# A change to a kernel

A Trainium2 kernel in Tile. Each change is traced through the code before it is run; then its result is given, and at the end why.

## The inputs

From the reference program:

~~~python
D_MODEL = 2048
BATCH = 1
SEQ = 256
DEPTH = 2
N_A_LAYERS = DEPTH // 2
N_B_LAYERS = DEPTH - N_A_LAYERS
SSM_EXPAND = 2
D_INNER = SSM_EXPAND * D_MODEL
SSM_HEAD_DIM = 64
SSM_HEADS = D_INNER // SSM_HEAD_DIM
SSM_GROUPS = 8
SSM_HEADS_PER_GROUP = SSM_HEADS // SSM_GROUPS
SSM_STATE = 128
CONV_K = 4
SSD_CHUNK = 256
CONV_DIM = D_INNER + 2 * SSM_GROUPS * SSM_STATE
A_IN_DIM = D_INNER + CONV_DIM + SSM_HEADS
GNORM_GROUPS = SSM_GROUPS
ATT_HEADS = 16
ATT_HEAD_DIM = D_MODEL // ATT_HEADS
ATT_WIDTH = ATT_HEADS * ATT_HEAD_DIM
B_IN_DIM = 2 * ATT_WIDTH
KV_DIM = 2 * ATT_WIDTH
MOBA_BLOCK = 256
MOBA_TOPK = 3
Q_CHUNK = 32
ROPE_THETA = 10000.0
EPS = 1e-5
kernel_name = "yoco_mamba2_moba_hybrid"
_drawn_inputs = setup_inputs
def setup_inputs(seed: int = 0) -> dict:
    key = jax.random.key(seed)
    ks = jax.random.split(key, 20)
    f32 = jnp.float32
    def nrm(k, shape, scale):
        return jax.random.normal(k, shape, f32) * scale
    def gain(k, shape):
        return 1.0 + 0.01 * jax.random.normal(k, shape, f32)
    dt = jnp.exp(jax.random.uniform(ks[5], (N_A_LAYERS, SSM_HEADS), f32)
                 * (math.log(0.1) - math.log(0.001)) + math.log(0.001))
    dt_bias = dt + jnp.log(-jnp.expm1(-dt))
    return {
        "x": jax.random.normal(ks[0], (BATCH, SEQ, D_MODEL), f32),
        "a_norm_g": gain(ks[1], (N_A_LAYERS, D_MODEL)),
        "a_w_in": nrm(ks[2], (N_A_LAYERS, D_MODEL, A_IN_DIM), D_MODEL ** -0.5),
        "a_conv_w": nrm(ks[3], (N_A_LAYERS, CONV_K, CONV_DIM), CONV_K ** -0.5),
        "a_conv_b": nrm(ks[4], (N_A_LAYERS, CONV_DIM), 0.01),
        "a_dt_bias": dt_bias,
        "a_A_log": jnp.log(jax.random.uniform(ks[6], (N_A_LAYERS, SSM_HEADS), f32, 1.0, 16.0)),
        "a_D": 1.0 + 0.1 * jax.random.normal(ks[7], (N_A_LAYERS, SSM_HEADS), f32),
        "a_gnorm_g": gain(ks[8], (N_A_LAYERS, D_INNER)),
        "a_w_out": nrm(ks[9], (N_A_LAYERS, D_INNER, D_MODEL), D_INNER ** -0.5),
        "kv_norm_g": gain(ks[10], (D_MODEL,)),
        "w_kv": nrm(ks[11], (D_MODEL, KV_DIM), D_MODEL ** -0.5),
        "b_norm_g": gain(ks[12], (N_B_LAYERS, D_MODEL)),
        "b_w_in": nrm(ks[13], (N_B_LAYERS, D_MODEL, B_IN_DIM), D_MODEL ** -0.5),
        "b_w_out": nrm(ks[14], (N_B_LAYERS, ATT_WIDTH, D_MODEL), ATT_WIDTH ** -0.5),
        "final_norm_g": gain(ks[15], (D_MODEL,)),
    }
def setup_inputs(seed=0):
    import zlib
    import numpy as np
    out = dict(_drawn_inputs(seed))
    spreads = {}
    factors = {'a_norm_g': 5.022,
     'a_conv_b': 5.757,
     'a_gnorm_g': 7.993,
     'kv_norm_g': 8.0,
     'b_norm_g': 8.0,
     'final_norm_g': 166.176,
     'a_D': 12.813}
    for name, (base, spread) in spreads.items():
        noise = np.random.default_rng([zlib.crc32(name.encode()), seed]).standard_normal(out[name].shape)
        drawn = base * np.exp(spread * noise) if base else spread * noise
        out[name] = __import__('jax').numpy.asarray(drawn.astype(out[name].dtype))
    for name, factor in factors.items():
        out[name] = (out[name] * factor).astype(out[name].dtype)
    return out
~~~

## The kernel

This version passes the check below. Parts that the changes do not touch are left out, as marked.

~~~python
import math
from contextlib import ExitStack
import concourse.bass as bass
import concourse.tile as tile
from concourse import mybir
from concourse._compat import with_exitstack
from concourse.masks import make_identity
F32 = mybir.dt.float32
F32R = mybir.dt.float32r
I32 = mybir.dt.int32
AF = mybir.ActivationFunctionType
OP = mybir.AluOpType
P = 128
L = 256
D = 2048
DI = 4096
CONV = 6144
NIN = 10304
G = 8
NH = 16
NEG = -1.0e30
EPS = 1e-5
RAW_BUFS = 4
HI_BUFS = 5
LOOK = 3
MAIN_BANKS = 4
LAG = 1000.0
LAG_END = 0.0
CATCH_UP = 0.3
MARGIN = 750.0
ORDER = "B0 d0 C0 x0 z0 x1 z1 x2 z2 x3 z3 B1 C1 x4 o0 z4 o1 x5 o2 z5 o3 x6 o10 z6 o11 x7 o12 z7 o13 p0 p1 p2 p3".split()
LOAD = 4700.0
WRITE = 5000.0
READ = 7000.0
CROSS = 180.0
class Slots:
    def __init__(self, pool, sizes, banks=None):
        self.pool, self.banks, self.held = pool, banks, {}
        self.shape = {t: shape for t, (shape, _) in sizes.items()}
        self.idle = {t: list(range(n)) for t, (_, n) in sizes.items()}
    def free(self, tag):
        return len(self.idle[tag])
    def make(self, tag, i):
        return self.pool.tile(self.shape[tag], F32, name=tag, tag=f"{tag}{i}", bufs=1)
    def take(self, tag):
        assert self.idle[tag], tag
        i = self.idle[tag].pop(0)
        t = self.make(tag, i)
        self.held[t.tensor.name, t.offset] = tag, i
        if self.banks is not None:
            self.banks.add(t.tensor.name)
        return t
    def give(self, key):
        tag, i = self.held.pop(key)
        self.idle[tag].append(i)
class Parts(Slots):
    def __init__(self, pool, tag, place, shape, n):
        super().__init__(pool, {tag: (shape, n)})
        self.place, self.n, self.tile = place, n, None
    def make(self, tag, i):
        if self.tile is None:
            rows, *cols = self.shape[tag]
            self.tile = self.pool.tile([rows, self.n, *cols], F32, name=tag, tag=self.place)
        return self.tile[:, i]
class Clock:
    def __init__(self):
        self.writes, self.reads, self.last, self.banks = {}, {}, 0.0, set()
    def part(self, a):
        if a.tensor.name in self.banks:
            return a.tensor.name, 0, 0
        row = a.ap[0][0]
        first = a.offset % row if row else a.offset
        return a.tensor.name, first, first + sum(step * (n - 1) for step, n in a.ap[1:])
    def after(self, log, part, engine):
        name, lo, hi = part
        return max([end + (engine.latency if by is engine else CROSS) for x, y, end, by in log.get(name, ())
                    if x <= hi and y >= lo], default=0.0)
    def put(self, log, part, end, engine):
        name, lo, hi = part
        log[name] = [e for e in log.get(name, ()) if e[0] < lo or e[1] > hi][-7:] + [(lo, hi, end, engine)]
class Paced:
    def __init__(self, clock, engine, cost, latency):
        self.clock, self.engine, self.cost, self.latency, self.ns = clock, engine, cost, latency, 0.0
    def __getattr__(self, name):
        call = getattr(self.engine, name)
        def run(out, *args, **kw):
            c = self.clock
            ins = [c.part(a) for a in (*args, *kw.values()) if isinstance(a, bass.AP)]
            to = c.part(out)
            start = max([self.ns, c.after(c.writes, to, self), c.after(c.reads, to, self)]
                        + [c.after(c.writes, i, self) for i in ins])
            self.ns = c.last = start + self.cost(name, out, args, kw)
            c.put(c.writes, to, self.ns, self)
            for i in ins:
                c.put(c.reads, i, self.ns, self)
            return call(out, *args, **kw)
        return run
class Side:
    def __init__(self, clock, engines, lag):
        self.gens, self.clock, self.engines, self.lag = [], clock, engines, lag
    def add(self, gen, ready=None):
        self.gens.append([gen, ready, self.clock.last])
    def advance(self, entry):
        gen, ready, _ = entry
        if ready is not None and not ready():
            return 0
        before = [e.ns for e in self.engines]
        at = 0.0
# ... lines 109 to 116 left out
    def some(self, most):
        PE = self.engines[0]
        for entry in list(self.gens):
            if most <= 0 or any(e.ns > PE.ns + self.lag() for e in self.engines):
                return
            if entry[2] <= PE.ns - MARGIN:
                most -= self.advance(entry)
    def step(self):
        return sum([self.advance(entry) for entry in list(self.gens)])
@with_exitstack
def trunk_kernel(ctx: ExitStack, tc: tile.TileContext, x, a_norm_g, a_w_in, a_conv_w, a_conv_b,
# ... lines 128 to 131 left out
    def is_ap(v):
        return isinstance(v, bass.AP)
    def pe_cost(name, out, args, kw):
        n = math.prod(out.shape[1:])
        if name == "transpose":
            return n / 1.2
        if kw["rhs"].dtype == F32R:
            return n / 2.4 + 13.5
        return 4 * n / 2.4 * (0.56 if out.shape[0] == 64 else 1.02)
    def act_cost(name, out, args, kw):
        fixed = 50.0 if args[0].tensor.name in clock.banks else 93.0
        return math.prod(out.shape[1:]) / 1.2 + fixed + 94.0 * sum(
            is_ap(kw.get(k)) for k in ("scale", "bias", "accum_out"))
    def dve_cost(name, out, args, kw):
        n = max(math.prod(a.shape[1:]) for a in (out, *filter(is_ap, args)))
        scalars = {"tensor_scalar": args[1:3], "scalar_tensor_tensor": args[1:2]}.get(name, ())
        return n / 0.96 + 69.0 + 60.0 * sum(map(is_ap, scalars))
    PE = Paced(clock, nc.tensor, pe_cost, 0.0)
    ACT = Paced(clock, nc.scalar, act_cost, 143.0)
    DVE = Paced(clock, nc.vector, dve_cost, 127.0)
    POOL, SP = nc.gpsimd, nc.sync
    def dram(t, offset, ap):
        return bass.AP(tensor=t.tensor, offset=t.offset + offset, ap=ap)
    const = ctx.enter_context(tc.tile_pool(name="const", bufs=1))
    big = ctx.enter_context(tc.tile_pool(name="big", bufs=1))
    wts = ctx.enter_context(tc.tile_pool(name="wts", bufs=RAW_BUFS))
    hbm = ctx.enter_context(tc.tile_pool(name="hbm", bufs=1, space=bass.MemoryType.DRAM))
    psum = ctx.enter_context(tc.tile_pool(name="psum", bufs=1, space=bass.MemoryType.PSUM))
    scratch = ExitStack()
    work = scratch.enter_context(tc.tile_pool(name="ssd", bufs=2, reuse_waits="tile"))
    S = [Slots(work, {"T": ([P, 512], 2), "u": ([P, 4, L], 1), "xs": ([P, 4, L], 3), "xd": ([P, 2, 512], 1),
                      "cb": ([P, 384], 4), "em": ([P, 2, 384], 2), "z": ([P, 1024], 1), "yt": ([P, 4, L], 2)})]
    banks = Slots(psum, {"s": ([P, 512], 8 - MAIN_BANKS)}, clock.banks)
    spare = Parts(big, "U", "y5", [P, 1024], 2)
    B = {}
    ctx.enter_context(tc.manual_schedule())
    left = [0.0]
    side = Side(clock, [PE, ACT, DVE], lambda: min(LAG, LAG_END + CATCH_UP * (left[0] - PE.ns)))
    def of(tag):
        return next(s for s in (banks, S[0], spare) if tag in s.shape)
    def can(*tags):
        return lambda: all(of(t).free(t) > 0 for t in tags)
    def take(tag):
        return of(tag).take(tag)
    freed = []
    def give(*tiles):
        for t in tiles:
            key = t.tensor.name, t.offset
            freed.append((next(s for s in (banks, S[0], spare) if key in s.held), key, clock.last))
    def settle(until):
        for f in [f for f in freed if f[2] <= until]:
            f[0].give(f[1])
            freed.remove(f)
    def force(until):
        settle(math.inf)
        while not until():
            assert side.step(), "side work waits for itself"
            settle(math.inf)
    def some(most):
        settle(PE.ns - MARGIN)
        side.some(most)
    def copied(t, begin=0.0, issue=700.0):
        copies[0] = max(PE.ns, copies[0], begin) + issue
        clock.put(clock.writes, clock.part(t), copies[0] + READ, POOL)
        return copies[0] + READ
    def make_room(tag):
        force(can(tag))
    blocks = []
    def block(w, ncols, col, ks, operand, form, evac, key):
        blocks.append(dict(w=w, ncols=ncols, col=col, ks=ks, operand=operand, form=form, evac=evac, key=key))
    units = []
    def lay_out():
        for b in blocks:
            ks = b["ks"][::16 if b["form"] == "dt" else 2]
            if b["form"] == "rows":
                units.extend([(b, k, None) for k in ks[:3]] + [(b, k, j) for j in (0, 1) for k in ks[3:]])
            else:
                units.extend((b, k, None) for k in ks)
        def late(first, n, m):
            i = next(i for i, u in enumerate(units) if u[0] is first)
            p, q = units[i:i + n], units[i + n:i + 2 * n]
            units[i:i + 2 * n] = p[:n - m] + q[:n - m] + p[n - m:] + q[n - m:]
        late(blocks[n_out], 8, 2)
        late(blocks[n_fin], 8, 2)
    RAW, HI, LO = {}, {}, {}
    loads, copies, ended = [0.0], [0.0], {}
    def load(u):
        if u >= len(units) or units[u][2] == 1:
            return
        b, k, _ = units[u]
        if b["form"] == "dt":
            t = wts.tile([P, 16, 64], F32, name="raw_dt", tag="raw")
            src = dram(b["w"], b["col"], [[b["ncols"], P], [P * b["ncols"], 16], [1, 64]])
        else:
            t = wts.tile([P, 2, 512], F32, name="raw", tag="raw")
            src = dram(b["w"], k * P * b["ncols"] + b["col"], [[b["ncols"], P], [P * b["ncols"], 2], [1, 512]])
        SP.dma_start(t, src)
        RAW[u] = t
        loads[0] = max(loads[0] + 1200.0, DVE.ns)
        clock.put(clock.writes, clock.part(t), loads[0] + LOAD, SP)
    def split(u):
        b, k, j = units[u]
        if j == 1:
            HI[u], LO[u] = HI.pop(("kept", k)), LO.pop(("kept", k))
            return lambda: None
        t = RAW.pop(u)
        shape = [P, 16, 64] if b["form"] == "dt" else [P, 2, 512]
        hi = wts.tile(shape, F32R, name="hi", tag="hi", bufs=HI_BUFS)
        lo = wts.tile(shape, F32R, name="lo", tag="lo", bufs=HI_BUFS)
        HI[u], LO[u] = hi, lo
        if j == 0:
            HI["kept", k], LO["kept", k] = hi, lo
        ACT.ns = max(ACT.ns, ended.get(u - HI_BUFS, 0.0))
        ACT.activation(hi, t, AF.Copy)
        return lambda: DVE.tensor_sub(lo, t, hi.bitcast(F32))
    accs = {}
    def bank(name):
        t = psum.tile([P, 512], F32, name=name, tag="mm", bufs=MAIN_BANKS)
        clock.banks.add(t.tensor.name)
        return t
    def products(u):
        b, k, row = units[u]
        acc = accs.setdefault(id(b), {})
        hi, lo, k0, k1 = HI.pop(u), LO.pop(u), b["ks"][0], b["ks"][-1]
        last = k + 1 == k1
        if b["form"] == "dt":
            ps = bank("ps_dt")
            for i in range(16):
                for w, n in ((hi, 2 * L), (lo, L)):
                    PE.matmul(ps[0:64, :n], lhsT=w[:, i, :], rhs=b["operand"](i)[:, :n],
                              start=i == 0 and w is hi, stop=i == 15 and w is lo)
            b["evac"](ps[0:64, :])
            some(4)
            return
        rows = (0, 1) if row is None else (row,)
        for j in rows:
            if k == k0:
                acc[j] = bank("ps")
            for i in range(2):
                xo = b["operand"](k + i)
                first, end = k + i == k0, k + i == k1
                xh, xl = xo[:, j * P:(j + 1) * P], xo[:, L + j * P:L + (j + 1) * P]
                PE.matmul(acc[j], lhsT=xh, rhs=hi[:, i, :], start=first, stop=False)
                PE.matmul(acc[j], lhsT=xh, rhs=lo[:, i, :], start=False, stop=False)
                PE.matmul(acc[j], lhsT=xl, rhs=hi[:, i, :], start=False, stop=end)
                if not end:
                    some(2)
            if last:
                b["evac"](acc[j], j)
            if u < 8:
                next(prep, None)
            some(2)
    def halves(ps):
        t = take("T")[:ps.shape[0], :L]
        ACT.activation(t, ps[:, L:2 * L], AF.Copy)
        S[0].give((t.tensor.name, t.offset))
        return ps[:, :L], t
    turned = [0]
    def turn(ps, t):
        if t == 0:
            make_room("U")
            st["U"] = take("U")
            turned[0] += 1
            st["D"] = hbm.tile([L, 512], F32, name="turned", tag=f"D{turned[0] % 2}")
        make_room("T")
        T, U, D = take("T"), st["U"], st["D"]
        DVE.transpose(T.rearrange("p (q j l) -> p q j l", q=4, j=4), ps.rearrange("p (j q l) -> p q j l", q=4, j=4))
        SP.dma_start(D[t * P:(t + 1) * P, :], T)
        written = DVE.ns + WRITE
        freed.append((S[0], (T.tensor.name, T.offset), written))
        if t:
            for q in range(4):
                src = bass.AP(tensor=D.tensor, offset=D.offset + q * P, ap=[[512, 32], [32 * 512, 8], [1, P]])
                POOL.dma_start(U[32 * q:32 * q + 32].rearrange("p (b c) -> p b c", b=8), src)
            return U, copied(U, written, 4 * 600.0)
        return U, None
    def by_channel(U):
        return U.rearrange("p (b j l) -> p j b l", b=8, j=4)
    def in_32s(a):
        return a.rearrange("p j (b l) -> p j b l", l=32)
    ga = const.tile([16, P], F32, name="ga")
    SP.dma_start(ga, dram(a_norm_g, 0, [[P, 16], [1, P]]))
    xl = [big.tile([P, D], F32, name=f"xl{t}", tag=f"y{4 + t}") for t in range(2)]
    xv = x[0].rearrange("(t p) d -> p t d", p=P)
    for h in range(4):
        for t in range(2):
            SP.dma_start(xl[t][:, h * 512:(h + 1) * 512], xv[:, t, h * 512:(h + 1) * 512])
    ident = const.tile([P, P], F32, name="ident")
    make_identity(nc, ident)
    em = take("em")
    vec = em[:112, 1, :P]
    row = 0
    for src, n in ((a_conv_b, 48), (a_gnorm_g, 32), (kv_norm_g, 16), (b_norm_g, 16)):
        POOL.dma_start(vec[row:row + n, :], dram(src, 0, [[P, n], [1, P]]))
        row += n
    cwr = em[:, 0, :256].rearrange("p (a b) -> p a b", a=2)[:96]
    POOL.dma_start(cwr, dram(a_conv_w, 0, [[P, 96], [96 * P, 2], [1, P]]))
    dta = const.tile([64, 2], F32, name="dta")
    POOL.dma_start(dta[:, 0:1], dram(a_dt_bias, 0, [[1, 64], [1, 1]]))
    POOL.dma_start(dta[:, 1:2], dram(a_A_log, 0, [[1, 64], [1, 1]]))
    dr = const.tile([32, 2], F32, name="dr")
    POOL.dma_start(dr, dram(a_D, 0, [[2, 32], [1, 2]]))
    tri = const.tile([P, 384], F32, name="tri", tag="c0")
    POOL.memset(tri, 1.0)
# ... lines 336 to 343 left out
        DVE.tensor_scalar(y.bitcast(I32), v.bitcast(I32), 1, None, op0=OP.logical_shift_right)
# ... lines 345 to 350 left out
        for _ in range(3):
# ... lines 352 to 360 left out
    def root(t, count):
        v, h, y, a = (t[:, i, :] for i in range(4))
        DVE.tensor_scalar(v, v, 1.0 / count, EPS, op0=OP.mult, op1=OP.add)
        ACT.activation(h, v, AF.Sqrt)
        DVE.reciprocal(y, h)
        DVE.tensor_mul(a, y, y)
        DVE.tensor_mul(a, a, v)
        DVE.tensor_scalar(a, a, -0.5, 1.5, op0=OP.mult, op1=OP.add)
        DVE.tensor_mul(y, y, a)
    ones = const.tile([P, 2], F32, name="ones")
    DVE.memset(ones[:, 0:1], 1.0)
    ACT.activation(ones[:, 1:2], ones[:, 0:1], AF.Sqrt)
    g_a = const.tile([P, 16], F32, name="g_a")
    pa = take("s")
    PE.transpose(pa[:, :16], ga, ident[:16, :16])
    ACT.activation(g_a, pa[:, :16], AF.Copy)
    banks.give((pa.tensor.name, pa.offset))
    ss = const.tile([P, 2, 4], F32, name="ss")
    early = big.tile([P, 2, 1024], F32, name="early", tag="y6")
    for h in range(4):
        ACT.activation(early[:, 0, :512], xl[0][:, h * 512:(h + 1) * 512], AF.Square, accum_out=ss[:, 0, h:h + 1])
        v = xl[1][:, h * 512:(h + 1) * 512]
        DVE.scalar_tensor_tensor(early[:, 1, :512], v, 1.0, v, op0=OP.mult, op1=OP.mult, accum_out=ss[:, 1, h:h + 1])
    nt = const.tile([P, 4, 2], F32, name="nt0")
    DVE.tensor_reduce(nt[:, 0, :], ss, axis=mybir.AxisListType.X, op=OP.add)
    r0 = nt[:, 2, :]
    def first_norm():
        root(nt, D)
    gv = const.tile([P, 112], F32, name="gv")
    cbias = const.tile([P, 48], F32, name="cbias")
    g_gn, g_kv, g_b = gv[:, 48:80], gv[:, 80:96], gv[:, 96:112]
    dw = em[:32, 1, P:2 * P].rearrange("p (a b) -> p a b", a=2)
    Dv = const.tile([P, 32], F32, name="Dv")
    cw = const.tile([P, 192], F32, name="cw")
    negA = const.tile([64, 1], F32, name="negA")
    def parameters():
        p = take("s")
        PE.transpose(p[:, 0:32], dw.rearrange("p a b -> p (a b)"), ident[:32, :32])
        PE.transpose(p[:, 128:224], cwr[:, 0, :], ident[:96, :96])
        PE.transpose(p[:, 224:320], cwr[:, 1, :], ident[:96, :96])
        PE.transpose(p[:, 320:432], vec, ident[:112, :112])
        ACT.activation(Dv, p[:, 0:32], AF.Copy)
        ACT.activation(cw, p[:, 128:320], AF.Copy, scale=0.5)
        ACT.activation(gv, p[:, 320:432], AF.Copy)
        give(p, em)
        DVE.tensor_scalar(cbias, gv[:, 0:48], 0.5, None, op0=OP.mult)
        ACT.activation(negA, dta[:, 1:2], AF.Exp)
        DVE.tensor_scalar(negA, negA, -1.0, None, op0=OP.mult)
    def operand(dst, v, gain):
        ACT.activation(dst[:, :L], v, AF.Copy, scale=gain)
        DVE.scalar_tensor_tensor(dst[:, L:], v, gain, dst[:, :L].bitcast(F32), op0=OP.mult, op1=OP.subtract)
    def operands(dst, v, n=L):
        ACT.activation(dst[:, :, :n], v, AF.Copy)
        DVE.tensor_sub(dst[:, :, n:], v, dst[:, :, :n].bitcast(F32))
    hT = big.tile([P, 16, 2 * L], F32R, name="hT", tag="op")
    yn = {}
    st = {}
    def normed(i):
        c = slice(i * 512, (i + 1) * 512)
        DVE.tensor_scalar(xl[0][:, c], xl[0][:, c], r0[:, 0:1], None, op0=OP.mult)
        if i == 0:
            DVE.tensor_scalar(xl[1][:, c], xl[1][:, c], r0[:, 1:2], None, op0=OP.mult)
        else:
            ACT.activation(xl[1][:, c], xl[1][:, c], AF.Copy, scale=r0[:, 1:2])
    def h_gen():
        for k in range(16):
            if k % 4 == 2 and k < 12:
                normed(k // 4 + 1)
            p = take("s")[:, :L]
            for t in range(2):
                PE.transpose(p[:, t * P:(t + 1) * P], xl[t][:, k * P:(k + 1) * P], ident)
            operand(hT[:, k, :], p, g_a[:, k:k + 1])
            st["h", k] = True
            banks.give((p.tensor.name, p.offset))
            yield
    def dt_evac(ps):
        a, t = halves(ps)
        w = big.tile([P, 5, L], F32, name="dtw", tag="y7")
        v = w[0:64, 0, :]
        DVE.scalar_tensor_tensor(v, a, dta[:, 0:1], t, op0=OP.add, op1=OP.add)
        side.add(dt_gen(w))
    def dt_gen(w):
        u, m, e, s, s2 = (w[0:64, i, :] for i in range(5))
        DVE.scalar_tensor_tensor(m, u, -1.0, u, op0=OP.mult, op1=OP.min)
        yield
        ACT.activation(e, m, AF.Exp)
        yield
        DVE.tensor_scalar(m, e, 2.0, None, op0=OP.add)
        DVE.reciprocal(s2, m)
        DVE.tensor_mul(s, e, s2)
        yield
        DVE.tensor_mul(s2, s, s)
        DVE.tensor_scalar(m, s2, 1.0 / 17, None, op0=OP.mult)
        for n in range(7, 0, -1):
            DVE.scalar_tensor_tensor(m, m, 1.0 / (2 * n + 1), s2, op0=OP.add, op1=OP.mult)
            if n % 2:
                yield
        DVE.scalar_tensor_tensor(m, m, 1.0, s, op0=OP.add, op1=OP.mult)
        DVE.tensor_scalar(e, u, 0.0, None, op0=OP.max)
        dt = s2
        DVE.scalar_tensor_tensor(dt, m, 2.0, e, op0=OP.mult, op1=OP.add)
        yield
        a, b = m, e
        DVE.tensor_scalar(b, dt, negA, None, op0=OP.mult)
        POOL.memset(u, 1.0)
        yield
        DVE.tensor_tensor_scan(a, u, b, 0.0, OP.mult, OP.add)
        yield
        AC = hbm.tile([64, L], F32, name="AC")
        POOL.dma_start(AC, a)
        st["AC"] = AC
        b = w[:, 2, :]
        DVE.tensor_copy(b[64:128, :], a)
        DVE.tensor_copy(b[0:64, :], dt)
        yield can("s")
        p = take("s")[:, :L].rearrange("p (t c) -> p t c", t=2)
        for t in range(2):
            PE.transpose(p[:, t, :], b[:, t * P:(t + 1) * P], ident)
        yield
        dal = const.tile([P, 2, P], F32, name="dal", tag="c2")
        ACT.activation(dal, p, AF.Copy)
        give(p)
        st["dal"] = dal
    def conv_gen(U, there, c, key, group=None):
        yield there
        yield can("u", "xs")
        u, v = take("u"), take("xs")
        ACT.activation(in_32s(u), by_channel(U), AF.Copy)
        give(U)
        yield
        for j in range(4):
            k = 3 * 48 + c + j
            ACT.activation(v[:, j, :], u[:, j, :], AF.Identity, bias=cbias[:, c + j:c + j + 1], scale=cw[:, k:k + 1])
        for i in (1, 2, 3):
            yield
            for j in range(4):
                k = (3 - i) * 48 + c + j
                DVE.scalar_tensor_tensor(v[:, j, i:], u[:, j, :L - i], cw[:, k:k + 1], v[:, j, i:],
                                         op0=OP.mult, op1=OP.add)
        yield
        ACT.activation(u, v, AF.Tanh)
        yield
        DVE.scalar_tensor_tensor(v, u, 1.0, v, op0=OP.add, op1=OP.mult)
        give(u)
        st[key] = v
        if group is None:
            return
        yield lambda: "dal" in st and can("xd")()
        xd = take("xd")
        for i in (0, 2):
            yield can("s")
            p = take("s").rearrange("p (t c) -> p t c", t=2)
            for e in range(2):
                for t in range(2):
                    PE.transpose(p[:, t, e * P:(e + 1) * P], v[:, i + e, t * P:(t + 1) * P], ident)
            yield
            h = 2 * (c + i)
            DVE.tensor_mul(xd[:, :, i * P:(i + 2) * P].rearrange("p t (h c) -> p t h c", h=4),
                           p.rearrange("p t (h c) -> p t h c", h=4),
                           st["dal"][:, :, h:h + 4, None].to_broadcast([P, 2, 4, 64]))
            give(p)
        st["xd", group] = xd
    def conv_evac(c, key, group=None):
        def evac(ps, t):
            U, there = turn(ps, t)
            if t:
                side.add(conv_gen(U, there, c, key, group))
        return evac
    def cb_gen(q):
        B, C = st.pop(("B", q)), st.pop(("C", q))
        for j in range(4):
            yield can("s", "cb")
            p, cb = take("s")[:, :384], take("cb")
            PE.matmul(p[:, 0:256], lhsT=B[:, j, 0:P], rhs=C[:, j, :], start=True, stop=True)
            PE.matmul(p[:, 256:384], lhsT=B[:, j, P:L], rhs=C[:, j, P:L], start=True, stop=True)
            yield
            DVE.tensor_mul(cb, p, tri)
            give(p)
            st["cb", 4 * q + j] = cb
        give(B, C)
    def c_evac(q):
        base = conv_evac(40 + 4 * q, ("C", q))
        def evac(ps, t):
            base(ps, t)
            if t:
                side.add(cb_gen(q), lambda: ("B", q) in st and ("C", q) in st)
        return evac
    def pair_gen(g, j):
        c = 4 * g + j
        E = take("em")
        AC = st["AC"]
        R = bass.AP(tensor=AC.tensor, offset=AC.offset + 2 * c * L, ap=[[0, P], [L, 2], [1, L]])
        POOL.dma_start(E[:, :, :L], R)
        yield copied(E)
        yield lambda: "dal" in st
        dal = st["dal"]
        for h in range(2):
            a = 64 + 2 * c + h
            ACT.activation(E[:, h, 256:384], E[:, h, P:L], AF.Relu, bias=dal[:, 1, a:a + 1], scale=-1.0)
            ACT.activation(E[:, h, 0:256], E[:, h, 0:256], AF.Relu, bias=dal[:, 0, a:a + 1], scale=-1.0)
        ACT.activation(E, E, AF.Exp, scale=-1.0)
        yield lambda: ("cb", g) in st
        DVE.tensor_mul(E, E, st["cb", g][:, None, :].to_broadcast([P, 2, 384]))
        yield lambda: ("xd", g) in st and can("s")() and (("y", g) in st or can("yt")())
        xd, xs = st["xd", g], st["xs", g]
        q = take("s")[:, :L]
        for h in range(2):
            PE.matmul(q[h * 64:(h + 1) * 64, :], lhsT=xd[:, 0, j * P + h * 64:j * P + (h + 1) * 64],
                      rhs=E[:, h, 0:256], start=True, stop=False)
        for h in range(2):
            PE.matmul(q[h * 64:(h + 1) * 64, P:L], lhsT=xd[:, 1, j * P + h * 64:j * P + (h + 1) * 64],
                      rhs=E[:, h, 256:384], start=False, stop=True)
        give(E)
        if ("y", g) not in st:
            st["y", g], st["n", g] = take("yt"), 0
        yield
# ... lines 577 to 580 left out
        if st["x", g] == 4:
            give(xs, xd, st["cb", g])
        yield lambda: ("z", g) in st
        z = st["z", g]
        y = y.rearrange("p (b l) -> p b l", l=32)
        DVE.scalar_tensor_tensor(y, y, 0.5, by_channel(z)[:, j], op0=OP.mult, op1=OP.mult)
        st["n", g] += 1
        if st["n", g] == 4 and g not in (1, 3):
            give(z)
    def norm_gen(g):
        y = st.pop(("y", g))
        if g > 4:
            yield lambda: ("done", "o13" if g == 7 else "o3") in st
        s = big.tile([P, 4, L], F32, name="squares", tag=f"y{g % 5}")
        ACT.activation(s, y, AF.Square)
# ... lines 596 to 600 left out
        for t in range(2):
            PE.transpose(p[:, t, :], s[:, 0, t * P:(t + 1) * P], ident)
        yield
        v = const.tile([P, 4, 2], F32, name=f"nt{g % 2}")
        DVE.tensor_reduce(v[:, 0, :], p, axis=mybir.AxisListType.X, op=OP.add)
        give(p)
        yield
# ... lines 608 to 610 left out
        R = take("s")[:, :L]
        for t in range(2):
            PE.transpose(R[:, t * P:(t + 1) * P], r[:, t:t + 1].to_broadcast([P, P]), ident)
        yield
        for j in range(4):
# ... lines 616 to 618 left out
        yn[g] = big.tile([P, 4, 2 * L], F32R, name=f"yn{g}", tag=f"y{g % 5}")
# ... lines 620 to 622 left out
        for j in range(4):
            st["yn", 4 * g + j] = True
    def z_gen(U, there, g):
        yield there
        if g in (1, 3):
            yield lambda: g == 1 or st.get(("n", 1)) == 4
            z = big.tile([P, 1024], F32, name=f"z{g}", tag="y6")
        else:
            yield can("z")
            z = take("z")
        ACT.activation(z, U, AF.Tanh, scale=0.5)
        yield
        DVE.scalar_tensor_tensor(z, z, 1.0, U, op0=OP.add, op1=OP.mult)
        give(U)
        st["z", g] = z
    def z_evac(g):
        def evac(ps, t):
            U, there = turn(ps, t)
            if t:
                side.add(z_gen(U, there, g))
        return evac
    def x_evac(g):
        base = conv_evac(4 * g, ("xs", g), g)
        def evac(ps, t):
            base(ps, t)
            if not t:
                return
            for j in range(4):
                side.add(pair_gen(g, j), lambda: "AC" in st and can("em")())
            side.add(norm_gen(g), lambda: st.get(("n", g)) == 4)
        return evac
    def h_op(k):
        return hT[:, k, :]
    def open_b():
        force(lambda: not side.gens)
        scratch.close()
        p = scratch.enter_context(tc.tile_pool(name="att", bufs=2, reuse_waits="tile"))
# ... lines 660 to 662 left out
        B["x1T"] = [p.tile([P, 8, L], F32, name=f"x1T{i}", tag=f"V{i}", bufs=1) for i in range(2)]
        cs = p.tile([P, 2, L], F32, name="cs", bufs=1)
        POOL.dma_start(cs, rope_cs)
        B["cs"] = cs
        negm = const.tile([P, L], F32, name="negm", tag="c1")
# ... lines 668 to 671 left out
    def x1_load():
        B["x1"] = [big.tile([P, D], F32, name=f"x1{t}", tag=f"y{7 - t}") for t in range(2)]
        for t in range(2):
            POOL.dma_start(B["x1"][t], xv[:, t])
        copies[0] = max(PE.ns, copies[0]) + 1200.0
        yield copies[0] + READ
        st["x1"] = True
    def x1_gen(n):
        p, x1 = B["p"], B["x1"]
        for k in range(4 * n, 4 * n + 4):
            yield can("s")
            q = take("s")[:, :L]
            for t in range(2):
                PE.transpose(q[:, t * P:(t + 1) * P], x1[t][:, k * P:(k + 1) * P], ident)
            if k < 4 * n + 2:
                t = k - 4 * n
                yield can("T")
                s = take("T")
                ACT.activation(s, x1[t][:, n * 512:(n + 1) * 512], AF.Square, accum_out=ss[:, t, n:n + 1])
                give(s)
                st["squares", n, t] = True
            yield
            operand(B["kvop"][:, k, :], q, g_kv[:, k:k + 1])
            st["kv", k] = True
            ACT.activation(B["x1T"][k // 8][:, k % 8, :], q, AF.Copy)
            give(q)
    def out_evac(n, last):
        def evac(ps, t):
            if "x1" not in st:
                force(lambda: "x1" in st)
            v = B["x1"][t][:, n * 512:(n + 1) * 512]
            DVE.tensor_add(v, ps, v)
            if t == 0 or not last:
                return
            if n == 0:
                B["kvop"] = big.tile([P, 16, 2 * L], F32R, name="kvop", tag="op")
            side.add(x1_gen(n))
            if n == 3:
                side.add(r1_gen())
                B["K"] = [big.tile([P, 8, L], F32, name=f"K{i}", tag=f"y{4 + i}") for i in range(2)]
        return evac
    def r1_gen():
        yield lambda: all(("squares", n, t) in st for n in range(4) for t in range(2))
        p = B["p"]
        r1 = p.tile([P, 4, 2], F32, name="r1", bufs=1)
        DVE.tensor_reduce(r1[:, 0, :], ss, axis=mybir.AxisListType.X, op=OP.add)
        yield
        yield from rsqrt(r1, D)
        r1 = r1[:, 2, :]
        r1h = p.tile([P, 2], F32, name="r1h", bufs=1)
        DVE.tensor_scalar(r1h, r1, 0.5, None, op0=OP.mult)
        B["r1h"] = r1h
        yield can("s")
        R = take("s")[:, :L]
        for t in range(2):
            PE.transpose(R[:, t * P:(t + 1) * P], r1[:, t:t + 1].to_broadcast([P, P]), ident)
        yield
        rB = const.tile([P, L], F32, name="rB", tag="c0")
        ACT.activation(rB, R, AF.Copy)
        give(R)
        yield
        csr = const.tile([P, 2, L], F32, name="csr", tag="c2")
        DVE.tensor_mul(csr, B["cs"], rB[:, None, :].to_broadcast([P, 2, L]))
        B["csr"] = csr
        bop = [big.tile([P, 4, 2 * L], F32R, name=f"bop{i}", tag=f"y{i}") for i in range(4)]
# ... lines 737 to 745 left out
        B["V"] = [p.tile([P, 2, 1024], F32, name=f"V{i}", tag=f"V{i}", bufs=1) for i in range(2)]
# ... lines 747 to 763 left out
    def rope(dst, u, cs):
        tmp = take("T")
        t, dst = in_32s(tmp.rearrange("p (h l) -> p h l", h=2)), in_32s(dst)
        cos, sin = (in_32s(cs[:, i:i + 1, :]).to_broadcast([P, 2, 8, 32]) for i in range(2))
        DVE.tensor_mul(t[0:64], u[64:128], sin[64:128])
        DVE.tensor_mul(t[64:128], u[0:64], sin[0:64])
        DVE.tensor_mul(dst, u, cos)
        DVE.tensor_add(dst, dst, t)
        give(tmp)
    class Half:
        def __init__(self, U, i, left):
            self.U, self.heads, self.left = U, by_channel(U)[:, 2 * i:2 * i + 2], left
        def read(self):
            self.left[0] -= 1
            if not self.left[0]:
                give(self.U)
    def two(U):
        left = [2]
        return [Half(U, i, left) for i in range(2)]
    def k_evac(n):
        def gen(half, there, h):
            yield there
            yield can("T")
            rope(B["K"][h // 8][:, h % 8:h % 8 + 2, :], half.heads, B["csr"])
            half.read()
            st["k", h] = True
        def evac(ps, t):
            U, there = turn(ps, t)
            if t:
                for i, half in enumerate(two(U)):
                    side.add(gen(half, there, 4 * n + 2 * i), lambda: "csr" in B)
        return evac
    def v_evac(n):
        def evac(ps, t):
            ACT.activation(B["V"][n // 2][:, t, n % 2 * 512:(n % 2 + 1) * 512], ps, AF.Copy,
                           scale=B["r1h"][:, t:t + 1])
            if n == 3 and t:
                B["oop"] = big.tile([P, 16, 2 * L], F32R, name="oop", tag="op")
        return evac
    scale = float(P) ** -0.5
    def att_gen(half, there, h0):
# ... lines 805 to 841 left out
        W = take("PT")
        for e in range(2):
            yield can("s")
            T = take("s")[:, :384]
            for i in range(3):
                PE.transpose(T[:, i * P:(i + 1) * P], E[:, e, i * P:(i + 1) * P], ident)
            yield
            ACT.activation(W[:, e, :], T, AF.Copy)
            give(T)
        give(E, m)
        yield can("s")
        o = take("s").rearrange("p (e l) -> p e l", e=2)
        for e in range(2):
            PE.matmul(o[:, e, :], lhsT=Vh[e][:, 0, :], rhs=W[:, e, 0:256], start=True, stop=False)
            PE.matmul(o[:, e, P:L], lhsT=Vh[e][:, 1, :], rhs=W[:, e, 256:384], start=False, stop=True)
        give(W)
        yield
        if ("z", h0) not in st:
            yield can("q")
            z = take("q")
            ACT.activation(z, o, AF.Copy)
            give(o)
            o = z
            yield lambda: ("z", h0) in st
        gate = st.pop(("z", h0))
        DVE.tensor_mul(gate.heads, in_32s(o), gate.heads)
# ... lines 868 to 870 left out
        gate.read()
        st["op", h0] = st["op", h0 + 1] = True
    def q_evac(n):
        def evac(ps, t):
            U, there = turn(ps, t)
            if t:
                for i, half in enumerate(two(U)):
                    side.add(att_gen(half, there, 4 * n + 2 * i))
        return evac
    def gate_gen(U, there, n):
        yield there
        for c in (slice(0, 512), slice(512, 1024)):
            yield can("T")
            th = take("T")
            ACT.activation(th, U[:, c], AF.Tanh, scale=0.5)
            yield
            DVE.scalar_tensor_tensor(U[:, c], th, 1.0, U[:, c], op0=OP.add, op1=OP.mult)
            give(th)
        for i, half in enumerate(two(U)):
            st["z", 4 * n + 2 * i] = half
    def zb_evac(n):
        def evac(ps, t):
            U, there = turn(ps, t)
            if t:
                side.add(gate_gen(U, there, n))
        return evac
    def b_op(k):
        return B["bop"][k // 4][:, k % 4, :]
    for n in range(4):
        block(w_kv, 2 * D, 512 * n, range(16), lambda k: B["kvop"][:, k, :], "x", k_evac(n), "kv")
    for n in range(4):
        block(w_kv, 2 * D, D + 512 * n, range(16), lambda k: B["kvop"][:, k, :], "x", v_evac(n), "kv")
    for kind, n in ("z0", "q0", "z1", "q1", "z2", "q2", "q3", "z3"):
        n = int(n)
        if kind == "q":
            block(b_w_in, 2 * D, 512 * n, range(16), b_op, "x", q_evac(n), "b")
        else:
            block(b_w_in, 2 * D, D + 512 * n, range(16), b_op, "x", zb_evac(n), "b")
    def fin_add(n, t, ps):
        v = B["x1"][t][:, n * 512:(n + 1) * 512]
        DVE.tensor_add(v, ps, v)
        make_room("T")
        s = take("T")
        ACT.activation(s, v, AF.Square, accum_out=ss[:, t, n:n + 1])
        give(s)
        return v
    def fin_evac(n):
        def evac(ps, t):
            if n == 1 and t == 0:
                ACT.activation(ones[:, 1:2], ones[:, 0:1], AF.Sqrt)
            if n == 0 and t == 0:
                B["gf"] = big.tile([P, D], F32, name="gf", tag="y0")
                POOL.dma_start(B["gf"], dram(final_norm_g, 0, [[0, P], [1, D]]))
            v = fin_add(n, t, ps)
            DVE.tensor_mul(v, v, B["gf"][:, n * 512:(n + 1) * 512])
        return evac
    def fin_part():
        p = B["p"].tile([P, 2], F32, name="part", bufs=1)
        DVE.tensor_reduce(p, ss[:, :, 0:3], axis=mybir.AxisListType.X, op=OP.add)
        B["part"] = p
    def last_evac(ps, t):
# ... lines 932 to 934 left out
        w = B["p"].tile([P, 4, 1], F32, name="sfin", bufs=2)
        DVE.tensor_add(w[:, 0, :], ss[:, t, 3:4], B["part"][:, t:t + 1])
        root(w, D)
        r = w[:, 2, :]
        o = B["x1"][t]
        for c in (0, 512):
            ACT.activation(o[:, c:c + 512], o[:, c:c + 512], AF.Copy, scale=r)
        DVE.tensor_scalar(o[:, 1024:1536], o[:, 1024:1536], r, None, op0=OP.mult)
        DVE.scalar_tensor_tensor(v, v, r, gf[:, 1536:], op0=OP.mult, op1=OP.mult)
        for c in (1024, 0, 1536, 512):
            SP.dma_start(dram(out, t * P * D + c, [[D, P], [1, 512]]), o[:, c:c + 512])
    n_fin = len(blocks)
    for n in range(4):
        block(b_w_out, D, 512 * n, range(16), lambda k: B["oop"][:, k, :], "rows" if n == 3 else "x",
              last_evac if n == 3 else fin_evac(n), "op")
    names = {id(blocks[i]): name for i, name in names.items()}
    lay_out()
    first_p = next(i for i, u in enumerate(units) if u[0] is blocks[n_out])
    for u in range(RAW_BUFS):
        load(u)
    warm = take("s")
    for h in range(4):
        PE.matmul(warm, lhsT=ident, rhs=xl[1][:, h * 512:(h + 1) * 512], start=True, stop=True)
    for i in range(2):
        PE.matmul(warm, lhsT=ident, rhs=RAW[0][:, i, :], start=True, stop=True)
    banks.give((warm.tensor.name, warm.offset))
    prep = h_gen()
    rest_of_first = split(0)
    load(RAW_BUFS)
    first_norm()
    normed(0)
    rest_of_first()
    for _ in range(3):
        next(prep)
    begun = 1
    for u in range(len(units)):
        while begun <= min(u + (1 if u < 7 else u - 5 if u < 7 + LOOK else LOOK), len(units) - 1):
            split(begun)()
            load(begun + RAW_BUFS)
            begun += 1
        if u == 2:
            DVE.tensor_copy(dw, dr[:, :, None].to_broadcast([32, 2, 64]))
        if u == 7:
            parameters()
        b, k, _ = units[u]
        need = b["key"], k + (15 if b["form"] == "dt" else 1)
        if need not in st:
            force(lambda: need in st)
        if u == first_p + 12:
            open_b()
        rest = (b["ks"][-1] + 1 - k) * (0.32e3 if b["form"] == "dt" else 1.36e3) * (0.5 if b["form"] == "rows" else 1.0)
        left[0] = PE.ns + rest
        products(u)
        ended[u] = PE.ns
        if k + 2 > b["ks"][-1]:
            st["done", names.get(id(b))] = True
    scratch.close()
_INS = ['x', 'a_norm_g', 'a_w_in', 'a_conv_w', 'a_conv_b', 'a_dt_bias', 'a_A_log', 'a_D', 'a_gnorm_g', 'a_w_out',
        'kv_norm_g', 'w_kv', 'b_norm_g', 'b_w_in', 'b_w_out', 'final_norm_g']
_OUTS = [((1, 256, 2048), 'float32')]
def _rope_table():
    import numpy as _np
    f = _np.float32
    inv = f(10000.0) ** (-_np.arange(0, 128, 2, dtype=f) / f(128))
    ang = _np.arange(256, dtype=f)[:, None] * inv[None, :]
    cos, sin = _np.cos(ang).T, _np.sin(ang).T
    return _np.ascontiguousarray(_np.stack([_np.concatenate([cos, cos]), _np.concatenate([sin, -sin])], axis=1),
                                 dtype=f)
def kernel(**inputs):
    import numpy as _np
    import concourse.bacc as _bacc
    import concourse.tile as _tile
    from concourse import mybir as _mybir
    from concourse.bass_utils import run_bass_kernel_spmd as _run
    nc = _bacc.Bacc("TRN2", target_bir_lowering=False, num_devices=1)
    arrays, args = {}, []
    named = [(name, _np.ascontiguousarray(inputs[name])) for name in _INS] + [("rope_cs", _rope_table())]
    for name, a in named:
        arrays[f"in_{name}_dram"] = a
        args.append(nc.dram_tensor(f"in_{name}_dram", a.shape, _mybir.dt.from_np(a.dtype), kind="ExternalInput").ap())
    for i, (shape, dtype) in enumerate(_OUTS):
        dt = _mybir.dt.from_np(_np.dtype(dtype))
        args.append(nc.dram_tensor(f"out_{i}_dram", shape, dt, kind="ExternalOutput").ap())
# ... lines 1018 to 1023 left out
~~~

## The check

Each version is built for the chip and then run in the instruction-level simulator with its race detector on. The run must end, and the outputs must be finite and agree with the reference within bounds. A version can fail by a data race, a semaphore race, a deadlock, NaN or inf, wrong values, a read of memory that it has not written, or a refusal by the build. The simulator fills memory that was never written with NaN and refuses most reads of bytes that still belong to an earlier tile. Tile gives a tile its slot at its first write; tiles of one tag take their slots in the order in which the code first writes them, while other ready work may be reordered; a deadlock over slots is found when the kernel is built.

## Change 1, to the kernel above

~~~diff
--- before.py
+++ after.py
@@ -225,7 +225,11 @@
         else:
             t = wts.tile([P, 2, 512], F32, name="raw", tag="raw")
             src = dram(b["w"], k * P * b["ncols"] + b["col"], [[b["ncols"], P], [P * b["ncols"], 2], [1, 512]])
-        SP.dma_start(t, src)
+        if u:
+            SP.dma_start(t, src)
+        else:
+            for i in range(2):
+                SP.dma_start(t[:, i, :], dram(b["w"], i * P * b["ncols"] + b["col"], [[b["ncols"], P], [1, 512]]))
         RAW[u] = t
         loads[0] = max(loads[0] + 1200.0, DVE.ns)
         clock.put(clock.writes, clock.part(t), loads[0] + LOAD, SP)
@@ -242,6 +246,11 @@
         if j == 0:
             HI["kept", k], LO["kept", k] = hi, lo
         ACT.ns = max(ACT.ns, ended.get(u - HI_BUFS, 0.0))
+        if not u:
+            for i in range(2):
+                ACT.activation(hi[:, i, :], t[:, i, :], AF.Copy)
+                DVE.tensor_sub(lo[:, i, :], t[:, i, :], hi[:, i, :].bitcast(F32))
+            return lambda: None
         ACT.activation(hi, t, AF.Copy)
         return lambda: DVE.tensor_sub(lo, t, hi.bitcast(F32))
     accs = {}
@@ -272,8 +281,8 @@
                 first, end = k + i == k0, k + i == k1
                 xh, xl = xo[:, j * P:(j + 1) * P], xo[:, L + j * P:L + (j + 1) * P]
                 PE.matmul(acc[j], lhsT=xh, rhs=hi[:, i, :], start=first, stop=False)
-                PE.matmul(acc[j], lhsT=xh, rhs=lo[:, i, :], start=False, stop=False)
-                PE.matmul(acc[j], lhsT=xl, rhs=hi[:, i, :], start=False, stop=end)
+                PE.matmul(acc[j], lhsT=xl, rhs=hi[:, i, :], start=False, stop=False)
+                PE.matmul(acc[j], lhsT=xh, rhs=lo[:, i, :], start=False, stop=end)
                 if not end:
                     some(2)
             if last:
@@ -287,7 +296,9 @@
         S[0].give((t.tensor.name, t.offset))
         return ps[:, :L], t
     turned = [0]
-    def turn(ps, t):
+    def turn(ps, t, rows=None):
+        if rows is not None:
+            ACT.activation(ps, ps, AF.Copy, scale=rows[:, t:t + 1])
         if t == 0:
             make_room("U")
             st["U"] = take("U")
@@ -313,9 +324,10 @@
     SP.dma_start(ga, dram(a_norm_g, 0, [[P, 16], [1, P]]))
     xl = [big.tile([P, D], F32, name=f"xl{t}", tag=f"y{4 + t}") for t in range(2)]
     xv = x[0].rearrange("(t p) d -> p t d", p=P)
-    for h in range(4):
+    def load_x(h):
         for t in range(2):
             SP.dma_start(xl[t][:, h * 512:(h + 1) * 512], xv[:, t, h * 512:(h + 1) * 512])
+    load_x(0)
     ident = const.tile([P, P], F32, name="ident")
     make_identity(nc, ident)
     em = take("em")
@@ -370,21 +382,29 @@
     ones = const.tile([P, 2], F32, name="ones")
     DVE.memset(ones[:, 0:1], 1.0)
     ACT.activation(ones[:, 1:2], ones[:, 0:1], AF.Sqrt)
+    ss = const.tile([P, 2, 4], F32, name="ss")
+    early = big.tile([P, 2, 1024], F32, name="early", tag="y6")
+    DVE.memset(early[:, 0, 512:], 1.0)
+    warm = take("s")
+    def warm_up(n):
+        for _ in range(n):
+            PE.matmul(warm, lhsT=early[:, 0, 512:512 + P], rhs=early[:, 0, 512:], start=True, stop=True)
+    warm_up(1)
     g_a = const.tile([P, 16], F32, name="g_a")
     pa = take("s")
     PE.transpose(pa[:, :16], ga, ident[:16, :16])
     ACT.activation(g_a, pa[:, :16], AF.Copy)
     banks.give((pa.tensor.name, pa.offset))
-    ss = const.tile([P, 2, 4], F32, name="ss")
-    early = big.tile([P, 2, 1024], F32, name="early", tag="y6")
-    for h in range(4):
+    warm_up(2)
+    banks.give((warm.tensor.name, warm.offset))
+    nt = const.tile([P, 4, 2], F32, name="nt0")
+    r0 = nt[:, 2, :]
+    def squares(h):
         ACT.activation(early[:, 0, :512], xl[0][:, h * 512:(h + 1) * 512], AF.Square, accum_out=ss[:, 0, h:h + 1])
         v = xl[1][:, h * 512:(h + 1) * 512]
         DVE.scalar_tensor_tensor(early[:, 1, :512], v, 1.0, v, op0=OP.mult, op1=OP.mult, accum_out=ss[:, 1, h:h + 1])
-    nt = const.tile([P, 4, 2], F32, name="nt0")
-    DVE.tensor_reduce(nt[:, 0, :], ss, axis=mybir.AxisListType.X, op=OP.add)
-    r0 = nt[:, 2, :]
     def first_norm():
+        DVE.tensor_reduce(nt[:, 0, :], ss, axis=mybir.AxisListType.X, op=OP.add)
         root(nt, D)
     gv = const.tile([P, 112], F32, name="gv")
     cbias = const.tile([P, 48], F32, name="cbias")
@@ -415,17 +435,8 @@
     hT = big.tile([P, 16, 2 * L], F32R, name="hT", tag="op")
     yn = {}
     st = {}
-    def normed(i):
-        c = slice(i * 512, (i + 1) * 512)
-        DVE.tensor_scalar(xl[0][:, c], xl[0][:, c], r0[:, 0:1], None, op0=OP.mult)
-        if i == 0:
-            DVE.tensor_scalar(xl[1][:, c], xl[1][:, c], r0[:, 1:2], None, op0=OP.mult)
-        else:
-            ACT.activation(xl[1][:, c], xl[1][:, c], AF.Copy, scale=r0[:, 1:2])
     def h_gen():
         for k in range(16):
-            if k % 4 == 2 and k < 12:
-                normed(k // 4 + 1)
             p = take("s")[:, :L]
             for t in range(2):
                 PE.transpose(p[:, t * P:(t + 1) * P], xl[t][:, k * P:(k + 1) * P], ident)
@@ -437,7 +448,14 @@
         a, t = halves(ps)
         w = big.tile([P, 5, L], F32, name="dtw", tag="y7")
         v = w[0:64, 0, :]
-        DVE.scalar_tensor_tensor(v, a, dta[:, 0:1], t, op0=OP.add, op1=OP.add)
+        DVE.tensor_add(v, a, t)
+        make_room("s")
+        p = take("s")[:, :L]
+        for i in range(2):
+            PE.transpose(p[:, i * P:(i + 1) * P], r0[:, i:i + 1].to_broadcast([P, P]), ident)
+        DVE.tensor_mul(v, v, p[0:64])
+        give(p)
+        DVE.tensor_scalar(v, v, dta[:, 0:1], None, op0=OP.add)
         side.add(dt_gen(w))
     def dt_gen(w):
         u, m, e, s, s2 = (w[0:64, i, :] for i in range(5))
@@ -522,7 +540,7 @@
         st["xd", group] = xd
     def conv_evac(c, key, group=None):
         def evac(ps, t):
-            U, there = turn(ps, t)
+            U, there = turn(ps, t, r0)
             if t:
                 side.add(conv_gen(U, there, c, key, group))
         return evac
@@ -637,7 +655,7 @@
         st["z", g] = z
     def z_evac(g):
         def evac(ps, t):
-            U, there = turn(ps, t)
+            U, there = turn(ps, t, r0)
             if t:
                 side.add(z_gen(U, there, g))
         return evac
@@ -950,28 +968,27 @@
     names = {id(blocks[i]): name for i, name in names.items()}
     lay_out()
     first_p = next(i for i, u in enumerate(units) if u[0] is blocks[n_out])
-    for u in range(RAW_BUFS):
-        load(u)
-    warm = take("s")
-    for h in range(4):
-        PE.matmul(warm, lhsT=ident, rhs=xl[1][:, h * 512:(h + 1) * 512], start=True, stop=True)
-    for i in range(2):
-        PE.matmul(warm, lhsT=ident, rhs=RAW[0][:, i, :], start=True, stop=True)
-    banks.give((warm.tensor.name, warm.offset))
     prep = h_gen()
-    rest_of_first = split(0)
-    load(RAW_BUFS)
-    first_norm()
-    normed(0)
-    rest_of_first()
+    for h in range(1, 3):
+        load(2 * h - 2)
+        load(2 * h - 1)
+        load_x(h)
     for _ in range(3):
         next(prep)
+    split(0)
+    load(4)
     begun = 1
     for u in range(len(units)):
         while begun <= min(u + (1 if u < 7 else u - 5 if u < 7 + LOOK else LOOK), len(units) - 1):
             split(begun)()
             load(begun + RAW_BUFS)
+            if begun == 1:
+                load_x(3)
             begun += 1
+        if u in (1, 3, 5, 6):
+            squares(u // 2)
+        if u == 7:
+            first_norm()
         if u == 2:
             DVE.tensor_copy(dw, dr[:, :, None].to_broadcast([32, 2, 64]))
         if u == 7:
~~~

### Trace

1. The diff, hunk by hunk.
 - `load`: unit 0's raw tile `[P,2,512]` arrives by two SP DMAs.
 - `split`: unit 0 fills `hi` and `lo` (bufs 5) one half at a time on ACT and DVE.
 - `products`: the second and third matmuls of each triple swap places, and `stop` moves with the position.
 - `turn`: optional ACT scaling of the mm bank in place by `rows[:, t:t+1]`.
 - x load: becomes `load_x(h)`, with only h=0 issued at once.
 - warm-up: runs from ones in `early` (tag y6) into one "s" bank; `squares(h)` is a function, and the reduce moves into `first_norm`.
 - `normed` is removed, so hT is built from raw x times g_a.
 - `dt_evac`: multiplies by a broadcast r0 through an "s" bank, then adds the bias.
 - `conv_evac` and `z_evac` pass `r0` to `turn`.
 - main loop: new order of loads, squares and first_norm.

2. Unit 0's load. The offset is `i * P * ncols + col`. The old pattern had k=0 and middle step `P * ncols`, so i=0 and i=1 address the same rows. Both halves of `t` are written before the ACT reads. In `split(0)`, `hi[:, i, :]` is written just before the `tensor_sub` that bitcasts it. The returned `lambda: None` is not needed by the caller. `load(4)` takes the fifth raw tile over four slots after `split(0)` has read raw 0. Closed.

3. Matmul flags. Per acc, the first issue is xh·hi with `start=first`, then xl·hi, then xh·lo with `stop=end`. One start covers the whole [P,512] bank, and the Trainium skill's PSUM page says that a start clears the bits of the bank. Later products add. The sum is the same set of three products. Closed.

4. Are x columns loaded before they are transposed?
 - h=0 is issued first. The loop `for h in range(1, 3)` gives loads 0, 1, x1, 2, 3, x2.
 - Three `next(prep)` calls use k=0..2, all in column block 0.
 - At u=0 the while loop has begun=1: split(1), load(5), load_x(3).
 - Each unit u<8 advances prep twice, so after unit u it stands at 5+2u. k=12 comes inside unit 4, after load_x(3). k=15 comes inside unit 6.
 - The need at unit u is ("h", 2u+1): u=0 needs h1 of 0..2, u=3 needs h7 of 0..8, and u=7 needs h15 of 0..15. Closed.

5. Squares. u in (1,3,5,6) gives u//2 = 0,1,2,3, so all eight `ss` columns are written before `first_norm` at u=7. That call precedes `products(7)`, whose evac is the first reader of r0. xl[1] lives at tag y5, where `spare` places U. U's first write comes from `turn` at t=1 of unit 7, after the last xl[1] read at unit 6. `early` at y6 is next replaced by z1, well after unit 6. Closed.

6. Warm-up. `early[:, 0, 512:]` is 512 columns set to 1.0 by DVE before the matmuls. lhsT is its first 128 columns. Squares write `early[:, 0, :512]` and `early[:, 1, :512]`, which are disjoint from it. The "s" tag has 8-4=4 banks; warm takes one, pa another, and both are given back. Closed.

7. `turn` scaling. Rows of ps are tokens t*128..t*128+127, and `r0[:, t:t+1]` holds those tokens' factors, so scaling after the product equals scaling x before it. ACT reads and writes fp32 PSUM, a 4-byte write that the Trainium skill's PSUM page allows. Tile orders it between the last matmul and `DVE.transpose`.

8. `dt_evac`. v = a + t reads one PSUM operand. The T slot was already given back inside `halves`, but the read is traced before `make_room("s")` can run side work. The transpose of a broadcast column puts r0 of token n in column n of every partition. `p[0:64]` matches v, and the bias is added after the multiply, as softplus needs. `give(p)` has key offset 0 of that bank. Closed.

9. How long must r0 live? `r0 = nt[:, 2, :]` with `nt = const.tile([P, 4, 2], F32, name="nt0")`. The pool is `tc.tile_pool(name="const", bufs=1)`. `norm_gen` has `v = const.tile([P, 4, 2], F32, name=f"nt{g % 2}")`, which for g=0 is also "nt0", same shape, no explicit tag. Does the default tag follow the name? The alternation `g % 2` has effect only if it does, and then both tiles use one slot. Before the change the last r0 reader was `normed(3)` at k=10 of the prep, long before norm_gen(0), so the sharing was harmless.

10. After the change, readers of r0 sit in every `conv_evac` and `z_evac`. ORDER runs "B0 d0 C0 x0 z0 x1 z1 x2 z2 x3 z3 B1 C1 x4 o0 z4 o1 x5 o2 z5 o3 x6 ... z7". norm_gen(0) becomes ready when ("n",0) is 4, after x0 and z0. Could it be postponed past z7? The "yn" keys that out blocks consume are set at its end by `st["yn", 4 * g + j] = True`. The out-block definitions are not printed, but o0 precedes z4, and `force(lambda: need in st)` would make its inputs first. Thus `DVE.tensor_reduce(v[:, 0, :], p, ...)`, the first write of the second "nt0", is traced before the scalings for z4, x5, z5, x6, z6, x7 and z7.

11. What does that write wait for? Tile releases a tile only after all its accessors, and the later `ACT.activation(ps, ps, AF.Copy, scale=rows[:, t:t+1])` calls are accessors of the old nt0. So the DVE reduce waits for ACT scalings coded later. Those scalings need matmuls of x5/z4, which lie behind o0's products in PE order, and o0 needs yn of group 0, which needs this reduce. `tc.manual_schedule()` also keeps the coded order. The loop closes with the single slot. Parts of `norm_gen` are left out, but its tile line and first write are printed.

12. SBUF growth: no new tile tag appears, and `early`, `ss` and `nt` keep their sizes. The PSUM tags are unchanged.

13. Weighing. Loads, flags, warm-up, dt arithmetic and scaling close. The one fault is the lifetime of r0: its slot "nt0" is wanted by norm_gen(0) while later evacuations still read it. The cycle exists on any schedule that keeps this order, and slot deadlocks are found when the kernel is built. The forecast is a deadlock. The remaining doubt is whether the default tag follows `name`.

Verdict before the run: it deadlocks (chance of passing: 6 in 100).

### Result

The version deadlocked.

~~~text
DeadlockException: Deadlock detected!
Tile nt0_1707 (needed by I-1708, InstTensorReduce from kernel.py::96) is waiting for a slot of tag 'nt0' (without tag= or offset=, a tile's tag is its name) of pool 'const' (bufs=1); all of that tag's slots are held by nt0_114.
Tile raw_1731 (needed by I-1732, InstDMACopy from kernel.py::229) is waiting for a slot of tag 'raw' (without tag= or offset=, a tile's tag is its name) of pool 'wts' (bufs=4); all of that tag's slots are held by raw_1617, raw_1648, raw_1670, raw_1702.
Tile em_1794 (needed by I-1795, InstDMACopy from kernel.py::571) is waiting for a slot of tag 'em1' of pool 'ssd' (bufs=1); all of that tag's slots are held by em_1567.
Tile hi_1827 (needed by I-1829, InstActivation from kernel.py::96) is waiting for a slot of tag 'hi' (without tag= or offset=, a tile's tag is its name) of pool 'wts' (bufs=5); all of that tag's slots are held by hi_1666, hi_1698, hi_1727, hi_1753, hi_1796.
If the tiles on a line above must be live at the same time, raise bufs= for their tag or give some of them another tag.
  line 1035, in kernel: with _tile.TileContext(nc) as tc:
~~~

## Trying a fix

Steps 9 to 11 found this fault. `nt0_1707`, needed by TensorReduce I-1708, is the `v` tile of `norm_gen`; `nt0_114`, which holds the one slot of 'nt0', is the tile behind `r0`. The raw, em and hi lines are work queued behind that cycle.

~~~diff
--- before.py
+++ after.py
@@ -398,5 +398,5 @@
     warm_up(2)
     banks.give((warm.tensor.name, warm.offset))
-    nt = const.tile([P, 4, 2], F32, name="nt0")
+    nt = const.tile([P, 4, 2], F32, name="r0")
     r0 = nt[:, 2, :]
     def squares(h):
~~~

The tile behind `r0` gets a tag of its own, so the reduce of `norm_gen` no longer waits for scalings coded after it, and "nt0" and "nt1" serve only `norm_gen`. The cost is one more slot of 4*2*4 = 32 bytes per partition in `const`. The remaining risks are that space total, a left-out tile that also uses the name, and a second fault behind the deadlock. The order of products, loads and evacuations was traced as closed. Chance of passing: 88 in 100.

The patched version passed the check.

The run confirms that a separate tag for the tile behind `r0` is enough for the check; the patched version was not run on a chip. The patch cures the fault and gives up no part of the change, for 32 bytes per partition. That the raw, em and hi lines are "work queued behind that cycle" is likely, as their release is not shown alone. Renaming the `v` tile of `norm_gen` is another place.

## Why change 1 failed

A tile's slot is released only after every access to it, and without `tag=` or `offset=` a tile's tag is its name; the message states the second rule. In the kernel before change 1 the last reader, `normed(3)` at k=10 of `h_gen`, was coded before the second tile's first write, so sharing the slot was harmless.

On a chip. The build stops while the instructions are being ordered, so no program exists and nothing reaches a chip.

The trace in hindsight. Steps 9 to 11 decided it: "both tiles use one slot", with later scalings holding the old one. The message settles the doubt over the default tag and the stop at a reduce. One false step, 5: "whose evac is the first reader of r0". `first_norm` calls `root`, whose `DVE.tensor_mul(a, y, y)` already reads those bytes; the evac is the first reader outside it. Step 10 rested on unprinted out-block definitions, and step 11's route through o0 is a likely one. Under `tc.manual_schedule()`, a shorter likely route is that the next units' `DVE.tensor_sub(lo, ...)` follow the reduce, so their matmuls and the scalings of those banks never come. The part of `norm_gen` before the reduce is partly left out too.

To carry over. When a change moves accesses of a tile to later code, look for every other tile of the pool whose tag, or name where neither `tag=` nor `offset=` is given, matches it, including names built by a format string. With one slot, and in straight code as here (no `If`, loop or `tc.block()`), the sharing adds no such cycle if the last access of the first tile is coded before the first write of the next. If an access is coded later, look for a route, through data, other slots or the order of an engine's queue, by which it needs that waiting write: such a route is a deadlock. With more slots, the same question arises for the write that finds them all held.
